# A change to a kernel

A Trainium2 kernel in raw Bass. Each change is traced through the code before it is run; then its result is given, and at the end why.

## The inputs

From the reference program:

~~~python
D_MODEL = 1024
BATCH = 1
SEQ = 512
DEPTH = 2
DEC_BATCH = 8
DEC_SEQ = 1
PAST_LEN = 512
PAGE_SIZE = 128
N_A_LAYERS = DEPTH // 2
N_B_LAYERS = DEPTH - N_A_LAYERS
SSM_EXPAND = 2
SSM_WIDTH = SSM_EXPAND * D_MODEL
SSM_GROUP = 16
SSM_GROUPS = SSM_WIDTH // SSM_GROUP
SSM_STATE = 64
SSM_CHUNK = 128
DT_MIN = 0.001
DT_MAX = 0.1
HEAD_DIM = 64
N_HEADS = D_MODEL // HEAD_DIM
ATTN_WIDTH = N_HEADS * HEAD_DIM
DILATION_GROUPS = ((128, 1), (512, 4), (2048, 16))
N_GROUPS = len(DILATION_GROUPS)
MAX_WINDOW = max(w for w, _ in DILATION_GROUPS)
ALIBI_MAX_EXP = 8.0
RMS_EPS = 1e-6
NEG_INF = -1e30
kernel_name = 'yoco_s5_dilated_alibi_step'
~~~

The reference program's inputs, by name, type and shape:

~~~text
x_prompt: float32 [1, 512, 1024]
x_sample: float32 [8, 1, 1024]
state_s5_re: float32 [1, 8, 128, 64]
state_s5_im: float32 [1, 8, 128, 64]
cache_kv: float32 [8, 512, 2, 16, 64]
a_norm_pre: float32 [1, 1024]
a_w_in: float32 [1, 1024, 4096]
a_lam_re: float32 [1, 128, 64]
a_lam_im: float32 [1, 128, 64]
a_log_dt: float32 [1, 128]
a_b_re: float32 [1, 128, 64, 16]
a_b_im: float32 [1, 128, 64, 16]
a_c_re: float32 [1, 128, 16, 64]
a_c_im: float32 [1, 128, 16, 64]
a_d: float32 [1, 2048]
a_w_glu: float32 [1, 2048, 4096]
a_b_glu: float32 [1, 4096]
a_w_out: float32 [1, 2048, 1024]
a_norm_post: float32 [1, 1024]
kv_norm: float32 [1024]
w_kv: float32 [1024, 2048]
b_norm_pre: float32 [1, 1024]
b_w_in: float32 [1, 1024, 4096]
b_w_out: float32 [1, 1024, 1024]
b_norm_post: float32 [1, 1024]
~~~

## The kernel

This version passes the check below. Parts that the changes do not touch are left out, as marked.

~~~python
import math
from contextlib import ExitStack
import concourse.bass as bass
from concourse import mybir
F32 = mybir.dt.float32
F32R = mybir.dt.float32r
ALU = mybir.AluOpType
ACT = mybir.ActivationFunctionType
AX_X = mybir.AxisListType.X
P = 128
D = 1024
DT = D // P
W2 = 2048
WT = W2 // P
SEQ = 512
NS = 8
TOK = SEQ + NS
CUTS = ((0, 256), (256, TOK))
G = 128
NP = G // 2
CH = 16
ST = 64
L = 8
NC = SEQ // L
EPS = 1e-6
C_FIRST = NC + 1
C_LAST = C_FIRST + NS
# ... lines 28 to 40 left out
    def at(self, name, shape, offset, dtype=F32):
        size = 4
        for n in shape[1:]:
            size *= n
        size = (size + 31) // 32 * 32
        assert self.base + offset + size <= self.end, (name, offset, size, self.end - self.base)
        return self.nc.alloc_sbuf_tensor_at(name, shape, dtype, offset=self.base + offset), offset + size
class Dense:
    def __init__(self, nc, mem, name, units, first):
        def sem(x):
            return nc.alloc_semaphore(f"{name}_{x}")
        self.nc = nc
        self.mem = mem
# ... lines 54 to 57 left out
        self.lo_ready = sem("lo_ready")
        self.unit_read = sem("unit_read")
        self.acc_free = [sem("acc_free0"), sem("acc_free1")]
    def load(self, sp, n, s, block):
        sp.wait_ge(self.lo_ready, n + 1)
        sp.dma_start(self.mem.raw[s][:, :, :], block).then_inc(self.landed[s], 16)
    def split_hi(self, act, n, s, turn):
        act.wait_ge(self.landed[s], 16 * (turn + 1))
        act.wait_ge(self.unit_read, n + 1)
        act.activation(self.mem.wh[s][:, :, :], self.mem.raw[s][:, :, :], ACT.Copy).then_inc(self.hi_ready, 1)
    def split_lo(self, pool, n, s):
        pool.wait_ge(self.hi_ready, n + 1)
        pool.tensor_tensor(self.mem.wl[s][:, :, :], self.mem.raw[s][:, :, :],
                           self.mem.wh[s][:, :, :].bitcast(F32), ALU.subtract).then_inc(self.lo_ready, 1)
    def start(self, pe):
        pe.sem_inc(self.unit_read, 2)
        for a in range(2):
            pe.sem_inc(self.acc_free[a], 1)
    def load_first(self, sp, before=None, total=0):
        for n in range(2):
            if before:
                sp.wait_ge(before.lo_ready, total + n + 1)
# ... lines 80 to 83 left out
    def split_hi_first(self, act, before=None, total=0):
        for n in range(2):
# ... lines 86 to 88 left out
            act.activation(self.mem.wh[n][:, :, :], self.mem.raw[n][:, :, :], ACT.Copy).then_inc(self.hi_ready, 1)
    def split_lo_first(self, pool):
        pool.sem_inc(self.lo_ready, 2)
# ... lines 92 to 95 left out
    def multiply(self, pe, n, s, a, xh, xl, k0, first, last):
        pe.wait_ge(self.lo_ready, n + 3)
        self.products(a, s, xh, xl, k0, first, last)
    def products(self, a, s, xh, xl, k0, first, last, wait_block=None):
        nc, mem = self.nc, self.mem
# ... lines 101 to 110 left out
    def first_tiles(self, pe, xh, xl, wait_block):
        nc, mem = self.nc, self.mem
        for a in range(2):
            pe.wait_ge(self.acc_free[a], 1)
        pe.wait_ge(self.lo_ready, 4)
# ... lines 116 to 124 left out
    def early_tile(self, pe, xh, xl, wait_block):
        for u in range(2):
            pe.wait_ge(self.lo_ready, u + 3)
# ... lines 128 to 139 left out
def paired(eng, start, end, body):
    if start % 2:
        body(start, 1, start // 2)
        start += 1
    if end - start >= 4:
        with eng.Fori(start // 2, end // 2) as h:
            body(2 * h, 0, h)
            body(2 * h + 1, 1, h)
    else:
        for i in range(start, end // 2 * 2):
            body(i, i % 2, i // 2)
    if end % 2:
        body(end - 1, 0, end // 2)
def plan(nc):
    mem = Memory(nc)
    o = 0
    mem.ident, o = mem.at("ident", [P, P], o)
    mem.ones, o = mem.at("ones", [P, P], o)
    mem.vec, o = mem.at("vec", [P, NVEC], o)
    mem.cst, o = mem.at("cst", [P, 8], o)
    o = 2048
    mem.xT, o = mem.at("xT", [P, DT, TOK], o)
    mem.acth_at = o
    mem.acth, o = mem.at("act_hi", [P, WT, TOK], o, F32R)
    mem.actl_at = o
    mem.actl, o = mem.at("act_lo", [P, WT, TOK], o, F32R)
    mem.ring_at = o
    mem.raw, mem.wh, mem.wl = [], [], []
# ... lines 168 to 175 left out
    mem.rest = o
    return mem
class Norm:
    def __init__(self, nc, mem, name, at):
        def sem(x):
            return nc.alloc_semaphore(f"{name}_{x}")
        self.nc, self.mem, self.name = nc, mem, name
        self.sq = []
# ... lines 184 to 190 left out
        self.root, at = mem.at(f"{name}_root", [P, TOK], at)
        self.rstd, at = mem.at(f"{name}_rstd", [P, TOK], at)
# ... lines 193 to 196 left out
    def start(self, pe):
        pe.sem_inc(self.summed, 2)
    def square(self, act, f, q, x):
        act.wait_ge(self.summed, f + 1)
        act.activation(self.sq[q][:, :], x, ACT.Square).then_inc(self.squared, 1)
    def add(self, pe, f, q, first=False, last=False):
        pe.wait_ge(self.squared, f + 1)
        for h, (lo, hi) in enumerate(CUTS):
# ... lines 205 to 209 left out
        for h, (lo, hi) in enumerate(CUTS):
# ... lines 211 to 217 left out
    def apply(self, v, gains, first, n0=0):
        mem = self.mem
        def low(f):
            v.wait_ge(self.act_hi, n0 + f + 1)
            v.tensor_tensor(mem.actl[:, first + f, :], self.tmp[f % 2][:, :],
                            mem.acth[:, first + f, :].bitcast(F32), ALU.subtract).then_inc(self.act_lo, 1)
# ... lines 224 to 232 left out
    def apply_tile(self, v, gains, first, f, n0):
        mem = self.mem
# ... lines 235 to 237 left out
        v.tensor_tensor(mem.actl[:, first + f, :], self.tmp[f % 2][:, :],
                        mem.acth[:, first + f, :].bitcast(F32), ALU.subtract).then_inc(self.act_lo, 1)
        v.wait_ge(self.act_lo, n0 + f + 1)
    def apply_tile_hi(self, act, first, f, n0):
        act.wait_ge(self.scaled, n0 + f + 1)
        act.activation(self.mem.acth[:, first + f, :], self.tmp[f % 2][:, :], ACT.Copy).then_inc(self.act_hi, 1)
    def apply_hi(self, act, first, n0=0):
        for f in range(DT):
            act.wait_ge(self.scaled, n0 + f + 1)
            act.activation(self.mem.acth[:, first + f, :], self.tmp[f % 2][:, :], ACT.Copy).then_inc(self.act_hi, 1)
NB = 8
BG = G // NB
BP = BG // 2
def couple(mem, v, a8, b, src, dst, terms, total, chain, n):
    x, y = (mem.XH[:, :, cols(b, BP), i:i + NC - 1:2] for i in (src, dst))
    for z in range(2):
        a = a8[:, z, :, cols(b, BP)].unsqueeze(3).broadcast_to([P, 2, BP, NC // 2])
        ins = v.tensor_tensor(terms[:, z, :, :, :], x, a, ALU.mult)
    ins.then_inc(chain, 1)
    v.wait_ge(chain, 3 * n + 1)
    v.tensor_tensor(total[:, :, :, :], terms[:, :, 0, :, :], terms[:, :, 1, :, :], ALU.add).then_inc(chain, 1)
    v.wait_ge(chain, 3 * n + 2)
    v.tensor_tensor(y, y, total[:, :, :, :], ALU.add).then_inc(chain, 1)
    v.wait_ge(chain, 3 * n + 3)
def intake(nc, mem, ten, dram):
    R = mem.rest
    mem.XH, o = mem.at("XH", [P, 2, NP, YC], R)
    xh_end = o
# ... lines 266 to 277 stand in the diff
    ust = []
    for s in range(2):
        t, o = mem.at(f"u_out{s}", [P, TOK], o)
        ust.append(t)
    cbd, o = mem.at("c_blockdiag", [P, BP, 2, 2, CH], o)
    skip, o = mem.at("skip_mask", [P, P], o)
    mem.a8, o = mem.at("a8_matrix", [P, 2, 2, NP], o)
    xtok, _ = mem.at("xtok", [P, SEQ // P, D], 2048)
    vrow, a = mem.at("vrow", [NVEC, P], R)
    lam, a = mem.at("lam", [NP, 2, P], a)
    ldt, a = mem.at("ldt", [NP, 2], a)
    dtr, a = mem.at("dtr", [NP, 2], a)
    lrow, a = mem.at("lrow", [NP, 4, P], a)
    ls, a = mem.at("ls", [P, 4, NP], a)
    dw, a = mem.at("disc", [P, 16, NP], a)
    tm, a = mem.at("powtmp", [P, 4, 4, NP], a)
    crow, a = mem.at("c_rows", [P, 2, CH, ST], a)
    xsam, a = mem.at("xsam", [NS, D], a)
    xsq, _ = mem.at("x_squares", [P, D], mem.acth_at)
    diag, a = mem.at("x_scale", [P, SEQ // P, P], a)
    diag_s, a = mem.at("x_scale_sample", [NS, NS], a)
    ssum, a = mem.at("x_sums", [P, 5], a)
    sroot, a = mem.at("x_roots", [P, 5], a)
    srstd, a = mem.at("x_rstd", [P, 5], a)
    xsn, a = mem.at("x_sample_normed", [P, DT, NS], a)
# ... lines 303 to 309 stand in the diff
    t1, a = mem.at("tab_t1", [P, BP, L, CH], a)
    terms, _ = mem.at("pair_terms", [P, 2, 2, BP, NC // 2], a - 4 * BP * L * CH)
    total, _ = mem.at("pair_sum", [P, 2, BP, NC // 2], a)
    t2, a = mem.at("tab_t2", [P, BP, L, CH], a)
    assert a <= mem.actl_at
    tab, a = [], mem.actl_at + DT * TOK * 4
    for s in range(2):
        t, a = mem.at(f"b_tab{s}", [P, BP, 2, P], a)
        tab.append(t)
    assert a <= mem.ring_at
    acc, aux = mem.acc, mem.aux
# ... lines 321 to 323 left out
    dn = Dense(nc, mem, "u_proj", 1, [w[:, :, cols(n)] for n in range(2)])
    mem.z_proj = nxt = Dense(nc, mem, "z_proj", 1, [w[:, :, W2 + P * n:W2 + P * n + P] for n in range(2)])
    with ExitStack() as ctx:
        def sem(x):
            return nc.alloc_semaphore(f"intake_{x}")
        v_in, c_in, h_in, l_in, b_in = (sem(x) for x in ("vec_in", "c_in", "h0_in", "lam_in", "b_in"))
        x_in = [sem(f"x_in{t}") for t in range(5)]
        masks, rows, dve = sem("masks"), sem("rows"), sem("dve_chain")
        dt_ready, l_full, v_full, v_moved = sem("dt_ready"), sem("lam_transposed"), sem("vec_transposed"), sem("vec_moved")
        a_in, a_out = sem("act_ask"), sem("act_done")
        summed, rooted, scale = sem("x_summed"), sem("x_rooted"), sem("x_scale_ready")
        xs_full, xs_scaled, x_full_n = sem("sample_transposed"), sem("sample_scaled"), sem("x_transposed")
        act_hi, act_lo = sem("act_hi"), sem("act_lo")
# ... lines 337 to 343 stand in the diff
        k_full, k_moved, c_mul = sem("k_full"), sem("k_moved"), sem("c_table")
        masked, paired_up = sem("skip_mask"), sem("paired_up")
        x_full, x_free = sem("x_full"), sem("x_free")
        block = ctx.enter_context(nc.Block())
        @block.sync
        def _(sp):
            for ri, name in enumerate(("a_lam_re", "a_lam_im")):
# ... lines 351 to 354 left out
            xp = ten["x_prompt"][0, :, :].rearrange("(c j) d -> j c d", j=L)
# ... lines 356 to 364 left out
            def store_chunks(b, s, turn):
                sp.wait_ge(U_in[s], 160 * turn + 160)
                at = dram["u_chunks"][bass.ds(b, 1), :, :, :].rearrange("b p g n -> (b p) g n")
                sp.dma_start(at, U[s][:, :, NS:UC]).then_inc(chunks_stored[s], 16)
            def store_and_gather(b, s, turn):
# ... lines 370 to 374 left out
                sp.wait_ge(chunks_stored[s], 16 * turn + 16)
                for j in range(L):
                    sp.dma_start(U[s][CH * j:CH * j + CH, :, NS:XC], su_p[j, :, cols(b, BG), :]).then_inc(U_in[s], 16)
                sp.dma_start(U[s][0:CH, :, NS + C_FIRST:UC], su_s[:, cols(b, BG), :]).then_inc(U_in[s], 16)
                sp.dma_start(U[s][P - CH:P, :, 0:NS], su_s[:, cols(b, BG), :]).then_inc(U_in[s], 16)
            sp.sem_inc(u_stored, 32)
            for s in range(2):
                sp.sem_inc(chunks_stored[s], 16)
            load(1)
            for ri, name in enumerate(("state_s5_re", "state_s5_im")):
# ... lines 385 to 391 left out
            paired(sp, 2, NB, batch)
            nxt.load_first(sp, dn, WT)
            store_chunks(NB - 2, 0, NB // 2 - 1)
# ... lines 395 to 402 stand in the diff
            pool.memset(mem.ones[:, :], 1.0)
            pool.memset(ssum[:, :], 1.0)
            pool.memset(mem.cst[:, :], EPS).then_inc(masks, 1)
            pool.wait_ge(masks, 2)
            pool.affine_select(out=mem.ident[:, :], in_=mem.ident[:, :], compare_op=ALU.not_equal, fill=1.0,
# ... lines 408 to 413 left out
            paired(pool, 2, WT, lambda n, q, h: dn.split_lo(pool, n, q))
            nxt.split_lo_first(pool)
        @block.scalar
        def _(act):
# ... lines 418 to 447 left out
            act.activation(mem.acth[:, 0:DT, SEQ:TOK], xsn[:, :, :], ACT.Copy).then_inc(act_hi, 1)
            for f in range(DT):
                high(f)
            def copy_u(m, i, b):
                dn.wait_tile(act, m)
                act.wait_ge(u_stored, 32 * b + 32)
                act.activation(ust[i][:, :], columns(mem.acc[i]), ACT.Copy).then_inc(u_copied, 1)
                act.wait_ge(u_copied, m + 1)
                act.sem_inc(dn.acc_free[i], 1)
            def copy_tab(b, r):
                act.wait_ge(tr_full, 4 * b + r + 1)
                act.activation(tabT[:, 2 * r:2 * r + 2, :, :],
                               aux[r % 2][:, :].rearrange("p (c z m) -> p c z m", c=2, z=2),
                               ACT.Copy).then_inc(tr_free, 1)
            def copy_x(b, r):
# ... lines 463 to 466 left out
                act.activation(mem.Xs[:, :, pair, :].rearrange("p z c n -> p c z n"), x[:, :, :, 0:NS],
                               ACT.Copy).then_inc(x_free, 1)
            def move(b, h):
                for r in range(2 * h, 2 * h + 2):
                    copy_x(b - 1, r)
                for r in range(2 * h, 2 * h + 2):
                    copy_tab(b, r)
            for b in range(2):
                for i in range(2):
                    copy_u(2 * b + i, i, b)
                    dn.split_hi(act, 2 * b + 2 + i, i, b + 1)
            for r in range(4):
                copy_tab(0, r)
# ... lines 480 to 498 stand in the diff
            def link(ins):
                count[0] += 1
                ins.then_inc(dve, 1)
                v.wait_ge(dve, count[0])
            v.wait_ge(dt_ready, 1)
            dtb = dtr[:, :].unsqueeze(2).broadcast_to([NP, 2, ST])
# ... lines 505 to 507 left out
            v.tensor_copy(lrow[:, 2:4, :], lam[:, :, :]).then_inc(rows, 1)
            v.wait_ge(l_full, 1)
            link(v.tensor_copy(ls[:, :, :], aux[2][:, 0:4 * NP].rearrange("p (q c) -> p q c", q=4)))
            v.sem_inc(a_in, 1)
# ... lines 512 to 523 left out
            v.sem_inc(a_in, 1)
# ... lines 525 to 531 left out
            nr, ar, ai, lr, li = dw[:, 8, :], mem.apow[:, 1, 0, :], mem.apow[:, 1, 1, :], ls[:, 2, :], ls[:, 3, :]
# ... lines 533 to 546 left out
            def powers(n):
                ar, ai = mem.apow[:, 1:n + 1, 0, :], mem.apow[:, 1:n + 1, 1, :]
# ... lines 549 to 556 left out
            def coefficients(j):
                ar, ai = mem.apow[:, L - 1 - j, 0, :], mem.apow[:, L - 1 - j, 1, :]
# ... lines 559 to 564 left out
            def low(f):
                v.wait_ge(act_hi, f + 2)
                v.scalar_tensor_tensor(mem.actl[:, f, 0:SEQ], aux[f % 3][:, :], mem.vec[:, V_APRE + f:V_APRE + f + 1],
                                       mem.acth[:, f, 0:SEQ].bitcast(F32), ALU.mult, ALU.subtract).then_inc(act_lo, 1)
# ... lines 569 to 574 left out
            v.tensor_tensor(diag[:, :, :], mem.ident[:, :].unsqueeze(1).broadcast_to([P, 4, P]),
                            srstd[:, 0:4].unsqueeze(2).broadcast_to([P, 4, P]), ALU.mult).then_inc(scale, 1)
            powers(4)
            v.wait_ge(xs_full, 1)
            v.tensor_tensor(xsn[:, :, :], aux[3][:, P:P + DT * NS].rearrange("p (f n) -> p f n", f=DT),
                            mem.vec[:, V_APRE:V_APRE + DT].unsqueeze(2).broadcast_to([P, DT, NS]), ALU.mult).then_inc(xs_scaled, 1)
            v.wait_ge(xs_scaled, 1)
            v.wait_ge(act_hi, 1)
            v.tensor_tensor(mem.actl[:, 0:DT, SEQ:TOK], xsn[:, :, :], mem.acth[:, 0:DT, SEQ:TOK].bitcast(F32),
                            ALU.subtract).then_inc(act_lo, 1)
# ... lines 585 to 590 left out
            def build(b, tab):
# ... lines 592 to 595 left out
                for z in range(2):
# ... lines 597 to 600 left out
                    v.tensor_tensor(tab[:, :, z, :], t1[:, :, :, :].rearrange("p c j i -> p c (j i)"),
                                    t2[:, :, :, :].rearrange("p c j i -> p c (j i)"),
                                    ALU.subtract if z == 0 else ALU.add).then_inc(mul_done, 1)
# ... lines 604 to 610 left out
            v.sem_inc(mul_done, 1)
# ... lines 612 to 618 left out
            v.tensor_reduce(skip[:, P - CH:P], mem.ident[:, :].rearrange("p (g i) -> p i g", i=CH), AX_X,
                            ALU.add).then_inc(masked, 1)
# ... lines 621 to 628 left out
            v.sem_inc(x_free, 2)
# ... lines 630 to 639 left out
            v.sem_inc(tr_free, 2)
# ... lines 641 to 655 left out
                couple(mem, v, mem.a8, b - 1, 1, 2, terms, total, paired_up, b - 1)
            paired(v, 1, NB - 1, batch)
            copy_k(NB - 1)
            v.wait_ge(x_free, 4 * NB - 2)
# ... lines 660 to 665 stand in the diff
            pe.sem_inc(x_full, 8)
            pe.wait_ge(masks, 3)
            pe.wait_ge(rows, 1)
            for q in range(4):
                ins = nc.tensor.transpose(aux[2][:, NP * q:NP * q + NP], lrow[:, q, :], mem.ident[0:NP, 0:NP])
            ins.then_inc(l_full, 1)
            pe.wait_ge(v_in, 16 * 7)
            nc.tensor.transpose(aux[3][:, 0:NVEC], vrow[:, :], mem.ident[0:NVEC, 0:NVEC]).then_inc(v_full, 1)
# ... lines 674 to 695 left out
            flat = brow[:, :, :, :].rearrange("c e p i -> c (e p) i")
# ... lines 697 to 769 left out
            pe.wait_ge(tab_ready, NB)
# ... lines 771 to 777 left out
            pe.wait_ge(dn.acc_free[0], NB + 1)
            nxt.tile(pe, 0, 0, 0, mem.acth, mem.actl)
            first_half(NB, 0, NB // 2 - 1)
            second_half(NB, 0)
def c_table(mem, v, b, t1, t2, out, mul, n):
# ... lines 783 to 786 left out
    for z in range(2):
# ... lines 788 to 792 left out
        if z == 0:
            v.tensor_tensor(out[:, :, 0, :], a, d, ALU.subtract).then_inc(mul, 1)
        else:
            v.scalar_tensor_tensor(out[:, :, 1, :], a, -1.0, d, ALU.mult, ALU.subtract).then_inc(mul, 1)
    v.wait_ge(mul, 6 * n + 7)
def gate_and_scan(nc, mem, ten, dram):
    o = mem.scan_at
    zst = []
    for s in range(2):
        t, o = mem.at(f"z_out{s}", [P, TOK], o)
        zst.append(t)
# ... lines 804 to 823 stand in the diff
            return nc.alloc_semaphore(f"scan_{x}")
# ... lines 825 to 832 stand in the diff
            for s in range(2):
                sp.sem_inc(z_stored[s], 16)
            def store(m, i):
                sp.wait_ge(z_copied, m + 1)
                sp.dma_start(dram["z"][cols(m), :], zst[i][:, :]).then_inc(z_stored[i], 16)
            def tile(m, i, h):
                dn.load(sp, m, i, w[:, :, bass.ds(W2 + m * P, P)])
                store(m - 2, i)
            for i in range(2):
# ... lines 842 to 855 stand in the diff
        @block.scalar
        def _(act):
            def silu(m, i, h):
                dn.wait_tile(act, m)
                act.wait_ge(z_stored[i], 16 * h + 16)
                act.activation(zst[i][:, :], columns(mem.acc[i]), ACT.Silu).then_inc(z_copied, 1)
                act.wait_ge(z_copied, m + 1)
                act.sem_inc(dn.acc_free[i], 1)
# ... lines 864 to 877 stand in the diff
            v.wait_ge(copied, 1)
# ... lines 879 to 886 stand in the diff
                was = mem.XH[:, :, :, 2 * c].unsqueeze(1).broadcast_to([P, 2, 2, NP])
                now = mem.XH[:, :, :, 2 * c + 2]
                v.tensor_tensor(m1[:, :, :, :], was, a16[:, :, :, :], ALU.mult).then_inc(step, 1)
                v.wait_ge(step, 3 * c + 3)
                v.tensor_tensor(m2[:, :, :], m1[:, :, 0, :], m1[:, :, 1, :], ALU.add).then_inc(step, 1)
                v.wait_ge(step, 3 * c + 4)
# ... lines 893 to 937 stand in the diff
    for s in range(2):
        for name, shape, l in (("toeplitz", [P, L, BG * CH], T), ("Uy", [P, BG, YC], U),
                               ("y_chunks", [YC, L, P], Yt)):
# ... lines 941 to 943 left out
    yt.append(mem.at("y_gelu1", [P, TOK], mem.actl_at + (WT - 1) * TOK * 4)[0])
    o = mem.ring_at
    t1, o = mem.at("c_t1", [P, BP, L, CH], o)
    t2, o = mem.at("c_t2", [P, BP, L, CH], o)
    for s in range(2):
        t, o = mem.at(f"c_tab{s}", [P, BP, 2, P], o)
        C8.append(t)
    C8 = [mem.C_early] + [C8[b % 2] for b in range(1, NB)]
    U = mem.U_early + [U[b % 2] for b in range(2, NB)]
# ... lines 953 to 958 stand in the diff
            return nc.alloc_semaphore(f"outputs_{x}")
        t_full, t_moved = sem("toeplitz_full"), sem("toeplitz_moved")
        U_in = [sem("U_in0"), sem("U_in1")]
        y_full, y_moved = sem("y_full"), sem("y_moved")
        r_full = sem("rows_full")
# ... lines 964 to 969 stand in the diff
            for b in range(2, NB):
# ... lines 971 to 979 stand in the diff
        @block.tensor
        def _(pe):
            def toeplitz(m):
                if m:
                    pe.wait_ge(t_moved, m)
                for j in range(L):
                    ins = nc.tensor.transpose(acc[0][:, P * j:P * j + P], mem.kts[:, m, CH * (7 - j):CH * (7 - j) + P],
                                              mem.ident[:, :])
                ins.then_inc(t_full, 1)
            def products(m):
# ... lines 990 to 1002 left out
                for c in range(4):
                    for z in range(2):
                        for e in range(2):
                            q = slice(64 * e, 64 * e + 64)
                            ins = nc.tensor.matmul(aux[2 * s + e][0:YC, P * c:P * c + P], mem.XH[q, z, 4 * m + c, :],
                                                   C8[b][q, 4 * s + c, z, :], start=False, stop=z == 1, skip_group_check=True)
                            if c == 3 and z == 1:
                                ins.then_inc(y_full, 1)
            def rows(m):
                pe.wait_ge(y_moved, 2 * m + 2)
                if m:
                    pe.wait_ge(gel, m)
                nc.tensor.transpose(acc[1][:, 255 + SEQ:256 + TOK], Yt[m % 2][NC:C_LAST, 0, :], mem.ident[NC:C_LAST, NC:C_LAST])
                for j in range(L):
# ... lines 1017 to 1022 stand in the diff
                    toeplitz(m + 1)
# ... lines 1024 to 1029 stand in the diff
        @block.scalar
        def _(act):
            def copy_t(m):
                act.wait_ge(t_full, m + 1)
                if m >= 4:
                    act.wait_ge(y_full, 2 * m - 6)
                act.activation(T[m // 2 % 2][:, :, P * (m % 2):P * (m % 2) + P],
                               acc[0][:, :].rearrange("p (j k) -> p j k", j=L), ACT.Copy).then_inc(t_moved, 1)
            def copy_y(m):
                if m >= 2:
                    act.wait_ge(r_full, m - 1)
                for h in range(2):
                    act.wait_ge(y_full, 2 * m + h + 1)
                    act.activation(Yt[m % 2][:, :, :].rearrange("n j (c e o) -> n e j c o", e=2, o=CH)[:, h, :, :, :],
                                   aux[2 * (m % 2) + h][0:YC, :].rearrange("n (c j o) -> n j c o", c=4, j=L),
                                   ACT.Copy).then_inc(y_moved, 1)
            def gelu(m):
                act.wait_ge(r_full, m + 1)
                act.wait_ge(lo_r, m + 1)
# ... lines 1049 to 1054 stand in the diff
                    copy_t(m + 1)
# ... lines 1056 to 1061 stand in the diff
        def _(v):
            v.sem_inc(lo_r, 2)
            v.sem_inc(mul, 1)
            def build(b):
                if b >= 3:
                    v.wait_ge(y_full, 4 * b - 4)
                c_table(mem, v, b, t1, t2, C8[b], mul, b - 1)
# ... lines 1069 to 1074 stand in the diff
                                ALU.subtract).then_inc(lo_r, 1)
            build(1)
            for b in range(1, NB):
# ... lines 1078 to 1083 stand in the diff
def glu(nc, mem, ten, dram):
    o = mem.rest
    mem.yh, o = mem.at("y_hi", [P, WT, TOK], o, F32R)
    mem.yl, o = mem.at("y_lo", [P, WT, TOK], o, F32R)
    mem.glu_end = o
# ... lines 1089 to 1094 left out
    with ExitStack() as ctx:
        def sem(x):
            return nc.alloc_semaphore(f"gate_{x}")
        dn = mem.glu
        w_out = blocks(ten["a_w_out"][0, :, :])
        mem.a_out = nxt = Dense(nc, mem, "a_out", 2, [w_out[:, 8 * n:8 * n + 8, 0:P] for n in range(2)])
        z_in = [sem("z_in0"), sem("z_in1")]
        gated, prod = sem("gated"), sem("product")
        hi_r, lo_r = sem("hi_ready"), sem("lo_ready")
        block = ctx.enter_context(nc.Block())
        @block.sync
        def _(sp):
# ... lines 1107 to 1113 left out
            sp.sem_inc(prod, 2)
# ... lines 1115 to 1123 left out
        def _(pe):
            paired(pe, 1, 2 * WT, lambda m, a, h: dn.tile(pe, m, a, h, mem.acth, mem.actl))
            nxt.start(pe)
            pe.wait_ge(dn.acc_free[0], WT + 1)
            nxt.early_tile(pe, mem.yh, mem.yl, lambda k: pe.wait_ge(lo_r, k + 3))
        @block.scalar
        def _(act):
            def high(i, s):
                act.wait_ge(prod, i + 3)
                act.activation(mem.yh[:, bass.ds(i, 1), :].rearrange("p o n -> p (o n)"), yt[s][:, :], ACT.Copy).then_inc(hi_r, 1)
            def tile(i, s, h, first=False):
# ... lines 1135 to 1141 left out
                act.activation(sg[s][:, :], columns(mem.acc[0]), ACT.Sigmoid,
                               bias=mem.vec[:, bass.ds(V_BGLU + WT + i, 1)]).then_inc(dn.acc_free[0], 1)
                dn.split_hi(act, 4 * i + 3, 1, 2 * i + 1)
            act.sem_inc(gated, 1)
# ... lines 1146 to 1150 left out
        def _(v):
            def tile(i, s, h):
                dn.wait_tile(v, 2 * i + 1)
                v.wait_ge(dn.acc_free[0], i + 2)
                v.scalar_tensor_tensor(sg[s][:, :], columns(mem.acc[1]), mem.vec[:, bass.ds(V_BGLU + i, 1)],
                                       sg[s][:, :], ALU.add, ALU.mult).then_inc(dn.acc_free[1], 1)
                v.wait_ge(dn.acc_free[1], i + 2)
                v.sem_inc(gated, 1)
# ... lines 1159 to 1163 left out
                v.tensor_tensor(mem.yl[:, at, :].rearrange("p o n -> p (o n)"), yt[s][:, :],
                                mem.yh[:, at, :].rearrange("p o n -> p (o n)").bitcast(F32), ALU.subtract).then_inc(lo_r, 1)
            v.sem_inc(lo_r, 2)
            paired(v, 0, WT, tile)
def residual(nc, mem, name, dn, ten_w, units, xh, xl, gains, o_at, norm_at, natural=False, next_norm=None,
             nxt=None, tokens=None):
    if tokens:
        ot = mem.xT
        xtok, at = mem.at(f"{name}_x", [P, SEQ // P, D], o_at)
        xsam, _ = mem.at(f"{name}_x_sample", [NS, D], at)
    else:
        ot, _ = mem.at(f"{name}_o", [P, DT, TOK], o_at)
    w = blocks(ten_w)
    with ExitStack() as ctx:
        def sem(x):
            return nc.alloc_semaphore(f"{name}_{x}")
# ... lines 1180 to 1230 left out
        def _(pe):
# ... lines 1232 to 1243 left out
            def transpose_x(f):
# ... lines 1245 to 1250 left out
                nc.tensor.transpose(mem.acc[f % 2][:, SEQ:TOK], xsam[:, P * f:P * f + P],
                                    mem.ident[0:NS, 0:NS]).then_inc(x_full, 1)
# ... lines 1253 to 1264 left out
        def _(v):
            def tile(m, a, h):
                dn.wait_tile(v, m)
                x = ot[:, bass.ds(m, 1), :].rearrange("p o n -> p (o n)")
                if natural:
                    v.tensor_copy(x[:, 0:SEQ].rearrange("p (j c) -> p j c", j=L),
                                  columns(mem.acc[a])[:, 0:SEQ].rearrange("p (c j) -> p j c", j=L))
                    v.tensor_copy(x[:, SEQ:TOK], columns(mem.acc[a])[:, SEQ:TOK]).then_inc(dn.acc_free[a], 1)
                else:
                    v.tensor_copy(x, columns(mem.acc[a])).then_inc(dn.acc_free[a], 1)
            paired(v, 0, DT, tile)
            nm.invert(v)
            for f in range(DT):
# ... lines 1278 to 1285 left out
                v.tensor_tensor(mem.xT[:, f, :], old, nm.tmp[f % 2][:, :], ALU.add).then_inc(added, 1)
            v.wait_ge(added, 2 * DT)
def ssm_out(nc, mem, ten, dram):
    mem.kv_norm = Norm(nc, mem, "norm_kv", mem.glu_end + 6 * TOK * 4)
    wk = blocks(ten["w_kv"])
    mem.proj = Dense(nc, mem, "proj", 1, [wk[:, :, cols(n)] for n in range(2)])
# ... lines 1292 to 1304 left out
def mixer(nc, mem, ten, dram):
# ... lines 1306 to 1316 left out
    knat, _ = mem.at("k_block", [P, 4, D], o)
# ... lines 1318 to 1338 left out
    rows, o = mem.at("sample_rows", [P, P], o)
# ... lines 1340 to 1357 left out
    for n, at in enumerate([x + half * i for i in range(4) for x in (mem.rest, k_end, k_end + 4 * half)] +
                           [s_at, s_at + half, q_at, q_at + half]):
# ... lines 1360 to 1370 left out
    ot, _ = mem.at("attn_out", [P, DT, TOK], mem.acth_at)
    kR, _ = mem.at("k_residue", [P, DT, TOK], mem.acth_at)
    zb, _ = mem.at("zb", [P, DT, TOK], mem.actl_at)
    mem.ylo, _ = mem.at("o_lo", [P, DT, TOK], mem.acth_at, F32R)
    mem.yhi, _ = mem.at("o_hi", [P, DT, TOK], mem.actl_at, F32R)
    acc, aux = mem.acc, mem.aux
# ... lines 1377 to 1381 left out
    mem.b_out = nxt = Dense(nc, mem, "b_out", 1, [w_out[:, :, cols(n)] for n in range(2)])
# ... lines 1383 to 1406 left out
    with ExitStack() as ctx:
        def sem(x):
            return nc.alloc_semaphore(f"mix_{x}")
        dn, nm = mem.proj, mem.kv_norm
        kv_ready, t_full, t_moved = sem("kv_ready"), sem("rows_transposed"), sem("rows_moved")
        kv_out, tab_in, kr_ready = sem("kv_stored"), sem("tables_in"), sem("k_residue_ready")
        q_ready, z_raw, z_ready = sem("q_ready"), sem("z_raw"), sem("z_ready")
        s_full, biased, minned = sem("scores"), sem("biased"), sem("row_min")
# ... lines 1415 to 1429 left out
        def _(sp):
# ... lines 1431 to 1445 left out
            def store_new_kv():
                sp.wait_ge(smp_moved, 1)
                out = ten["s_kv"][:, SEQ - 1, :, :, :].rearrange("s z h d -> z s (h d)")
                for z in range(2):
                    for f in range(DT):
                        at = NS * (DT * z + f)
                        sp.dma_start(out[z, :, cols(f)], rows[at:at + NS, :]).then_inc(new_kv, 16)
# ... lines 1453 to 1499 left out
            for n in range(2):
                sp.wait_ge(dn.lo_ready, TILES + n + 1)
                sp.dma_start(mem.raw[n][:, :, :], nxt.first[n]).then_inc(nxt.landed[n], 16)
# ... lines 1503 to 1505 left out
        def _(pool):
            def finish_unit(n):
# ... lines 1508 to 1510 left out
                pool.tensor_tensor(x[:, 2, :], x[:, 2, :], x[:, 3, :], ALU.add).then_inc(scaled, 1)
# ... lines 1512 to 1524 left out
        def _(pe):
# ... lines 1526 to 1545 left out
            def scores(n):
# ... lines 1547 to 1559 left out
                for g in range(2):
                    for half, out in heads:
                        ins = nc.tensor.matmul(out[:, 256 + P * g:256 + P * g + P], q[half, 1 + g, cols(r)],
                                               kR[half, f, cols(r)], start=True, stop=True)
                        if g:
                            ins.then_inc(s_full, 1)
# ... lines 1566 to 1626 left out
            def turn_new_kv():
                pe.wait_ge(kv_ready, 2 * DT)
                nc.tensor.transpose(aux[3][:, 0:P], kvs[:, :, :, :].rearrange("p z f s -> p (z f s)"),
                                    mem.ident[:, :]).then_inc(smp_full, 1)
# ... lines 1631 to 1657 left out
            for t in range(Q0, TILES):
# ... lines 1659 to 1662 left out
                pe.wait_ge(dn.lo_ready, t + 3)
# ... lines 1664 to 1709 left out
        def _(v):
            count = [0]
            def link(ins):
                count[0] += 1
                ins.then_inc(dve, 1)
                v.wait_ge(dve, count[0])
            def kv_tile(m):
# ... lines 1717 to 1725 left out
                v.sem_inc(kv_ready, 1)
# ... lines 1727 to 1732 left out
            def bias(n):
# ... lines 1734 to 1736 left out
                v.wait_ge(s_full, n + 1)
# ... lines 1738 to 1763 left out
            def low(f):
                v.wait_ge(y_hi, f + 1)
                v.tensor_tensor(mem.ylo[:, f, 0:SEQ], ot[:, f, 0:SEQ], mem.yhi[:, f, 0:SEQ].bitcast(F32),
                                ALU.subtract).then_inc(y_lo, 1)
# ... lines 1768 to 1780 left out
            def softmax():
# ... lines 1782 to 1790 left out
                v.sem_inc(d_min, 1)
# ... lines 1792 to 1798 left out
            def normalize():
# ... lines 1800 to 1806 left out
                v.sem_inc(d_norm, 1)
# ... lines 1808 to 1851 left out
            v.tensor_tensor(mem.ylo[:, :, SEQ:TOK], y_s[:, :, :], mem.yhi[:, :, SEQ:TOK].bitcast(F32),
                            ALU.subtract).then_inc(ys_lo, 1)
# ... lines 1854 to 1980 left out
def write_y(nc, mem, ten, dram):
    yo, o = mem.at("y_rows", [P, 4, D], mem.acth_at)
    ys, o = mem.at("y_sample_rows", [NS, D], o)
    acc = mem.acc
    with ExitStack() as ctx:
        def sem(x):
            return nc.alloc_semaphore(f"write_{x}")
# ... lines 1988 to 2031 left out
def trunk(nc, ten, phases=99):
    mem = plan(nc)
# ... lines 2034 to 2038 left out
    with ExitStack() as ctx:
        mem.acc = [ctx.enter_context(nc.psum_tensor(f"acc{a}", [P, 1024], F32)) for a in range(2)]
        mem.aux = [ctx.enter_context(nc.psum_tensor(f"aux{a}", [P, 512], F32)) for a in range(4)]
        mem.cache_moved = nc.alloc_semaphore("cache_moved")
# ... lines 2043 to 2052 left out
    at = 4 * (n % 32)[:, None, None] + np.arange(4)[None, :, None]
# ... lines 2054 to 2069 left out
    arrays, ten = {}, {}
# ... lines 2071 to 2073 left out
        ten[name] = nc.dram_tensor(name, a.shape, mybir.dt.from_np(a.dtype), kind="ExternalInput").ap()
# ... lines 2075 to 2077 left out
        ten[name] = nc.dram_tensor(name, shape, F32, kind="ExternalOutput").ap()
# ... lines 2079 to 2081 left out
~~~

## The check

Each version is built for the chip and then run in the instruction-level simulator with its race detector on. The run must end, and the outputs must be finite and agree with the reference within bounds. A version can fail by a data race, a semaphore race, a deadlock, NaN or inf, wrong values, a read of memory that it has not written, or a refusal by the build. The simulator fills memory that was never written with NaN and refuses most reads of bytes that still belong to an earlier tile.

## Change 1, to the kernel above

~~~diff
--- before.py
+++ after.py
@@ -266,12 +266,11 @@
     mem.Ct, o = mem.at("Ct", [P, 2, NP, CH], o)
     mem.apow, o = mem.at("apow", [P, L + 1, 2, NP], o)
     mem.kts, o = mem.at("kernel_rows", [P, WT, 2 * P - CH], o)
-    mem.p3_at = o
-    mem.Xs, o = mem.at("Xs", [P, 2, NP, NS], o)
-    mem.scan_at = o
+    mem.p3_at = mem.scan_at = o
     mem.Bt, o = mem.at("Bt", [P, 2, NP, CH], o)
     mem.cb, o = mem.at("cb", [P, L, 2, NP], o)
     U = []
+    mem.ux_at = o
     for s in range(2):
         t, o = mem.at(f"Ux{s}", [P, BG, UC], o)
         U.append(t)
@@ -303,7 +302,11 @@
     a = max(a, R + 4 * NP * YC)
     h0row, a = mem.at("h0row", [NP, 2, NS, P], a)
     assert a <= xh_end
-    mem.C_early, _ = mem.at("c_tab_early", [P, BP, 2, P], 2048)
+    mem.Xs, a = mem.at("Xs", [P, 2, NP, NS], 2048)
+    mem.C_early, a = mem.at("c_tab_early", [P, BP, 2, P], a)
+    mem.so, a = mem.at("state_out", [P, 2, NS, NP], a)
+    mem.srow, _ = mem.at("state_rows", [NP, 2, NS + 1, P], 2048)
+    assert a <= mem.acth_at
     a = mem.acth_at + DT * TOK * 4
     brow, _ = mem.at("b_rows", [P, 2, ST, CH], a)
     tabT, a = mem.at("b_tabT", [P, BP, 2, P], a)
@@ -337,7 +340,7 @@
         b_full, b_moved, c_full, c_moved, h_full, h_moved = sem("b_transposed"), sem("b_moved"), sem("c_transposed"), sem("c_moved"), sem("h0_transposed"), sem("h0_moved")
         zeroed = sem("zeroed")
         u_copied, u_stored = sem("u_copied"), sem("u_stored")
-        chunks_stored = [sem("chunks_stored0"), sem("chunks_stored1")]
+        mem.chunks_stored = chunks_stored = [sem("chunks_stored0"), sem("chunks_stored1")]
         U_in = [sem("U_in0"), sem("U_in1")]
         tab_ready, mul_done = sem("tab_ready"), sem("mul_done")
         tr_full, tr_free = sem("tr_full"), sem("tr_free")
@@ -395,8 +398,6 @@
             store_and_gather(NB - 1, 1, NB // 2 - 1)
             nxt.load_second(sp, [w[:, :, W2 + P * n:W2 + P * n + P] for n in range(2, 4)])
             store_chunks(NB - 1, 1, NB // 2 - 1)
-            for s in range(2):
-                sp.wait_ge(chunks_stored[s], 16 * (NB // 2) + 16)
         @block.gpsimd
         def _(pool):
             pool.memset(mem.ident[:, :], 0.0).then_inc(masks, 1)
@@ -480,19 +481,20 @@
             def batch(b, q, h):
                 for i in range(2):
                     copy_u(2 * b + 2 + i, i, b + 1)
+                    move(b, i)
                     dn.split_hi(act, 2 * b + 4 + i, i, b + 2)
-                    move(b, i)
             paired(act, 1, NB - 2, batch)
             for i in range(2):
                 copy_u(WT - 2 + i, i, NB - 1)
+                move(NB - 2, i)
                 act.wait_ge(nxt.landed[i], 16)
                 act.wait_ge(dn.unit_read, WT + i + 1)
                 act.activation(mem.wh[i][:, :, :], mem.raw[i][:, :, :], ACT.Copy).then_inc(nxt.hi_ready, 1)
-                move(NB - 2, i)
             for i in range(2):
                 move(NB - 1, i)
             for r in range(4):
                 copy_x(NB - 1, r)
+            nxt.split_hi(act, 2, 0, 1)
         @block.vector
         def _(v):
             count = [0]
@@ -660,6 +662,7 @@
             couple(mem, v, mem.a8, NB - 2, 1, 2, terms, total, paired_up, NB - 2)
             v.sem_inc(c_mul, 1)
             c_table(mem, v, 0, t1, t2, mem.C_early, c_mul, 0)
+            nxt.split_lo(v, 2, 0)
         @block.tensor
         def _(pe):
             dn.start(pe)
@@ -804,20 +807,18 @@
     a16, o = mem.at("a16_matrix", [P, 2, 2, NP], o)
     m1, o = mem.at("scan_terms", [P, 2, 2, NP], o)
     m2, o = mem.at("scan_sum", [P, 2, NP], o)
-    so, o = mem.at("state_out", [P, 2, NS + 1, NP], o)
-    s1, o = mem.at("state_t1", [P, NS, NP], o)
-    s2, o = mem.at("state_t2", [P, NS, NP], o)
-    srow, o = mem.at("state_rows", [NP, 2, NS + 1, P], o)
+    sq, o = mem.at("a_squares", [P, 3, NP], o)
+    assert o <= mem.ux_at
     a = mem.acth_at + DT * TOK * 4
     mem.terms, a = mem.at("couple_terms", [P, 2, 2, BP, NC // 2], a)
     mem.total, a = mem.at("couple_sum", [P, 2, BP, NC // 2], a)
+    mem.final_at = a
     terms, total = mem.terms, mem.total
     a, mem.U_early = mem.actl_at + DT * TOK * 4, []
     for s in range(2):
         t, a = mem.at(f"Uy_early{s}", [P, BG, YC], a)
         mem.U_early.append(t)
     a8, a = mem.at("a8_kept", [P, 2, 2, NP], a)
-    aux = mem.aux
     w = blocks(ten["a_w_in"][0, :, :])
     with ExitStack() as ctx:
         def sem(x):
@@ -825,8 +826,7 @@
         dn = mem.z_proj
         z_copied, u_early = sem("z_copied"), sem("u_early")
         z_stored = [sem("z_stored0"), sem("z_stored1")]
-        step, fin, ended, chain, copied = (sem(x) for x in ("step", "final", "states_ready", "coupled", "a8_copied"))
-        s_full, s_free, s_out = sem("rows_full"), sem("rows_moved"), sem("rows_stored")
+        step, chain, copied = (sem(x) for x in ("step", "coupled", "a8_copied"))
         block = ctx.enter_context(nc.Block())
         @block.sync
         def _(sp):
@@ -842,14 +842,11 @@
                 store(i, i)
             paired(sp, 4, WT, tile)
             for s in range(2):
+                sp.wait_ge(mem.chunks_stored[s], 16 * (NB // 2) + 16)
+            for s in range(2):
                 sp.dma_start(mem.U_early[s][:, :, :], dram["u_chunks"][s, :, :, :]).then_inc(u_early, 16)
             for i in range(2):
                 store(WT - 2 + i, i)
-            sp.wait_ge(s_free, 5)
-            for z, (pn, sn) in enumerate((("p_re", "s_re"), ("p_im", "s_im"))):
-                sp.dma_start(ten[pn][0, 0, :, :].rearrange("(c e) p -> c (e p)", e=2), srow[:, z, 0, :]).then_inc(s_out, 16)
-                sp.dma_start(ten[sn][0, :, :, :].rearrange("s (c e) p -> c s (e p)", e=2), srow[:, z, 1:NS + 1, :]).then_inc(s_out, 16)
-            sp.wait_ge(s_out, 64)
             sp.wait_ge(u_early, 32)
             for s in range(2):
                 sp.wait_ge(z_stored[s], 16 * (WT // 2) + 16)
@@ -864,14 +861,15 @@
             def tile(m, i, h):
                 silu(m - 2, i, h - 1)
                 dn.split_hi(act, m, i, h)
-            paired(act, 2, WT, tile)
+            silu(0, 0, 0)
+            paired(act, 3, WT, tile)
             for i in range(2):
                 silu(WT - 2 + i, i, WT // 2 - 1)
         @block.vector
         def _(v):
             for z in range(2):
-                v.tensor_tensor(s1[:, z, :], mem.apow[:, L, z, :], mem.apow[:, L, z, :], ALU.mult)
-            ins = v.tensor_tensor(s1[:, 2, :], mem.apow[:, L, 0, :], mem.apow[:, L, 1, :], ALU.mult)
+                v.tensor_tensor(sq[:, z, :], mem.apow[:, L, z, :], mem.apow[:, L, z, :], ALU.mult)
+            ins = v.tensor_tensor(sq[:, 2, :], mem.apow[:, L, 0, :], mem.apow[:, L, 1, :], ALU.mult)
             ins.then_inc(step, 1)
             couple(mem, v, mem.a8, NB - 1, 1, 2, terms, total, chain, 0)
             v.tensor_copy(a8[:, :, :, :], mem.a8[:, :, :, :]).then_inc(copied, 1)
@@ -879,8 +877,8 @@
             mem.a8 = a8
             v.wait_ge(step, 1)
             for z in range(2):
-                v.tensor_tensor(a16[:, z, z, :], s1[:, 0, :], s1[:, 1, :], ALU.subtract)
-                ins = v.tensor_scalar(a16[:, z, 1 - z, :], s1[:, 2, :], 4.0 * z - 2.0, None, ALU.mult)
+                v.tensor_tensor(a16[:, z, z, :], sq[:, 0, :], sq[:, 1, :], ALU.subtract)
+                ins = v.tensor_scalar(a16[:, z, 1 - z, :], sq[:, 2, :], 4.0 * z - 2.0, None, ALU.mult)
             ins.then_inc(step, 1)
             v.wait_ge(step, 2)
             for c in range(NC // 2):
@@ -893,45 +891,14 @@
                 v.tensor_tensor(now, now, m2[:, :, :], ALU.add).then_inc(step, 1)
                 v.wait_ge(step, 3 * c + 5)
                 if c % 3 == 2:
-                    dn.split_lo(v, c // 3 + 2, c // 3 % 2)
-            count = [0]
-            def link(ins):
-                count[0] += 1
-                ins.then_inc(fin, 1)
-                v.wait_ge(fin, count[0])
-            hr, hi = (mem.XH[:, z, :, C_FIRST:C_LAST].rearrange("p c s -> p s c") for z in range(2))
-            ar = mem.apow[:, 1, 0, :].unsqueeze(1).broadcast_to([P, NS, NP])
-            ai = mem.apow[:, 1, 1, :].unsqueeze(1).broadcast_to([P, NS, NP])
-            for z, (x, y, op) in enumerate(((hr, hi, ALU.subtract), (hi, hr, ALU.add))):
-                v.tensor_copy(so[:, z, 0, :], mem.XH[:, z, :, NC])
-                v.tensor_tensor(s1[:, :, :], x, ar, ALU.mult)
-                link(v.tensor_tensor(s2[:, :, :], y, ai, ALU.mult))
-                link(v.tensor_tensor(s1[:, :, :], s1[:, :, :], s2[:, :, :], op))
-                link(v.tensor_tensor(so[:, z, 1:NS + 1, :], s1[:, :, :],
-                                     mem.Xs[:, z, :, :].rearrange("p c s -> p s c"), ALU.add))
-                dn.split_lo(v, 12 + z, z)
-            v.sem_inc(ended, 1)
+                    dn.split_lo(v, c // 3 + 3, (c // 3 + 3) % 2)
             for b in range(NB // 2):
                 couple(mem, v, mem.a8, b, 0, 1, terms, total, chain, b + 1)
-                if b % 2:
-                    dn.split_lo(v, 14 + b // 2, b // 2)
-            rows = srow[:, :, :, :].rearrange("p z s m -> p (z s) m")
-            for r in range(5):
-                n = min(4, 18 - 4 * r)
-                v.wait_ge(s_full, r + 1)
-                v.tensor_copy(rows[:, 4 * r:4 * r + n, :],
-                              aux[r % 4][0:NP, 0:P * n].rearrange("p (s m) -> p s m", m=P)).then_inc(s_free, 1)
+                if b < 3:
+                    dn.split_lo(v, 13 + b, (13 + b) % 2)
         @block.tensor
         def _(pe):
             paired(pe, 1, WT, lambda m, a, h: dn.tile(pe, m, a, h, mem.acth, mem.actl))
-            pe.wait_ge(ended, 1)
-            flat = so[:, :, :, :].rearrange("p z s c -> p (z s) c")
-            for r in range(5):
-                if r == 4:
-                    pe.wait_ge(s_free, 1)
-                for q in range(4 * r, min(4 * r + 4, 18)):
-                    ins = nc.tensor.transpose(aux[r % 4][0:NP, P * (q % 4):P * (q % 4) + P], flat[:, q, :], mem.ident[:, :])
-                ins.then_inc(s_full, 1)
 def outputs(nc, mem, ten, dram):
     o = mem.p3_at
     T, U, Yt, yt, C8 = [], [], [], [], []
@@ -953,6 +920,10 @@
     w_glu = blocks(ten["a_w_glu"][0, :, :])
     mem.glu = nxt = Dense(nc, mem, "glu", 2, [w_glu[:, 8 * n:8 * n + 8, W2:W2 + P] for n in range(2)])
     assert o <= mem.rest
+    s1, o = mem.at("state_t1", [P, NS, NP], mem.final_at)
+    s2, o = mem.at("state_t2", [P, NS, NP], o)
+    assert o <= mem.acth_at + 4 * 13 * TOK
+    so, srow = mem.so, mem.srow
     acc, aux = mem.acc, mem.aux
     with ExitStack() as ctx:
         def sem(x):
@@ -964,6 +935,9 @@
         mul, tab = sem("mul_done"), sem("tab_ready")
         gel, hi_r, lo_r = sem("gelu_done"), sem("hi_ready"), sem("lo_ready")
         chain = sem("coupled")
+        fin, ended = sem("final"), sem("states_ready")
+        s_full, s_free, s_out = sem("state_rows_full"), sem("state_rows_moved"), sem("state_rows_stored")
+        rows_flat = srow[:, :, :, :].rearrange("p z s m -> p (z s) m")
         block = ctx.enter_context(nc.Block())
         @block.sync
         def _(sp):
@@ -971,9 +945,14 @@
                 if b >= 4:
                     sp.wait_ge(y_full, 4 * b - 4)
                 sp.dma_start(U[b][:, :, :], dram["u_chunks"][b, :, :, :]).then_inc(U_in[b % 2], 16)
+            sp.wait_ge(s_free, 6)
+            for z, (pn, sn) in enumerate((("p_re", "s_re"), ("p_im", "s_im"))):
+                sp.dma_start(ten[pn][0, 0, :, :].rearrange("(c e) p -> c (e p)", e=2), srow[:, z, 0, :]).then_inc(s_out, 16)
+                sp.dma_start(ten[sn][0, :, :, :].rearrange("s (c e) p -> c s (e p)", e=2), srow[:, z, 1:NS + 1, :]).then_inc(s_out, 16)
             sp.wait_ge(mul, 6 * (NB - 1) + 1)
             nxt.load_first(sp)
             nxt.load_second(sp, [w_glu[:, 8 * n:8 * n + 8, 0:P] for n in range(2)])
+            sp.wait_ge(s_out, 64)
         @block.gpsimd
         def _(pool):
             nxt.split_lo_first(pool)
@@ -1017,6 +996,15 @@
                     ins = nc.tensor.transpose(acc[1][:, 256 + NC * j:256 + NC * j + NC], Yt[m % 2][0:NC, j, :],
                                               mem.ident[0:NC, 0:NC])
                 ins.then_inc(r_full, 1)
+            def state_rows(r):
+                pe.wait_ge(ended, 2)
+                if r:
+                    pe.wait_ge(s_free, r)
+                for i, at in enumerate((0, P, 1024 - P)):
+                    z, n = divmod(3 * r + i, NS + 1)
+                    ins = nc.tensor.transpose(acc[1][0:NP, at:at + P],
+                                              so[:, z, n - 1, :] if n else mem.XH[:, z, :, NC], mem.ident[:, :])
+                ins.then_inc(s_full, 1)
             toeplitz(0)
             for m in range(WT):
                 if m + 1 < WT:
@@ -1024,6 +1012,8 @@
                 products(m)
                 if m:
                     rows(m - 1)
+                if 9 <= m < 15:
+                    state_rows(m - 9)
             rows(WT - 1)
             nxt.start(pe)
             nxt.early_tile(pe, mem.acth, mem.actl, lambda k: pe.wait_ge(lo_r, k + 3))
@@ -1049,6 +1039,11 @@
                 act.activation(yt[m % 2][:, :], columns(acc[1]), ACT.Gelu_apprx_tanh).then_inc(gel, 1)
                 act.wait_ge(gel, m + 1)
                 act.activation(mem.acth[:, m, :], yt[m % 2][:, :], ACT.Copy).then_inc(hi_r, 1)
+            def copy_state_rows(r):
+                act.wait_ge(s_full, r + 1)
+                act.activation(rows_flat[:, 3 * r:3 * r + 2, :],
+                               acc[1][0:NP, 0:2 * P].rearrange("p (s m) -> p s m", m=P), ACT.Copy)
+                act.activation(rows_flat[:, 3 * r + 2, :], acc[1][0:NP, 1024 - P:1024], ACT.Copy).then_inc(s_free, 1)
             copy_t(0)
             for m in range(WT):
                 if m + 1 < WT:
@@ -1056,6 +1051,8 @@
                 copy_y(m)
                 if m:
                     gelu(m - 1)
+                if 9 <= m < 15:
+                    copy_state_rows(m - 9)
             nxt.split_hi_first(act)
             gelu(WT - 1)
         @block.vector
@@ -1069,6 +1066,21 @@
                 v.sem_inc(tab, 1)
                 if b <= NB // 2:
                     couple(mem, v, mem.a8, b + 3, 0, 1, mem.terms, mem.total, chain, b - 1)
+            count = [0]
+            def link(ins):
+                count[0] += 1
+                ins.then_inc(fin, 1)
+                v.wait_ge(fin, count[0])
+            def final(z):
+                hr, hi = (mem.XH[:, y, :, C_FIRST:C_LAST].rearrange("p c s -> p s c") for y in range(2))
+                x, y, op = ((hr, hi, ALU.subtract), (hi, hr, ALU.add))[z]
+                ar = mem.apow[:, 1, 0, :].unsqueeze(1).broadcast_to([P, NS, NP])
+                ai = mem.apow[:, 1, 1, :].unsqueeze(1).broadcast_to([P, NS, NP])
+                v.tensor_tensor(s1[:, :, :], x, ar, ALU.mult)
+                link(v.tensor_tensor(s2[:, :, :], y, ai, ALU.mult))
+                link(v.tensor_tensor(s1[:, :, :], s1[:, :, :], s2[:, :, :], op))
+                link(v.tensor_tensor(so[:, z, :, :], s1[:, :, :], mem.Xs[:, z, :, :].rearrange("p c s -> p s c"), ALU.add))
+                v.sem_inc(ended, 1)
             def low(m):
                 v.wait_ge(hi_r, m + 1)
                 v.tensor_tensor(mem.actl[:, m, :], yt[m % 2][:, :], mem.acth[:, m, :].bitcast(F32),
@@ -1078,6 +1090,8 @@
                 low(2 * b - 2)
                 if b + 1 < NB:
                     build(b + 1)
+                if b in (3, 4):
+                    final(b - 3)
                 low(2 * b - 1)
             for m in range(WT - 2, WT):
                 low(m)
~~~

### Trace

1. Hunks in order.
 - intake layout: `Xs` leaves the space after `kernel_rows`; `p3_at = scan_at`; `ux_at` is new.
 - Offset 2048: `Xs`, `C_early` and `so` in a row, with `srow` over the first two.
 - `chunks_stored` becomes a member of `mem`; its final wait leaves intake.
 - ACT in intake: `move` goes before the high split, and `nxt.split_hi(act, 2, 0, 1)` is added. DVE adds `nxt.split_lo(v, 2, 0)`.
 - scan: `so`, `s1`, `s2`, `srow` go and `sq` comes; the final-state work goes; split numbers shift; SP gains the `chunks_stored` wait.
 - outputs: `s1`/`s2` at `final_at`; semaphores `fin`, `ended`, `s_full`, `s_free`, `s_out`; `state_rows` on PE in `acc[1]`; `copy_state_rows` on ACT; `final` on DVE; SP stores.

2. Bytes at 2048. `Xs` is 2·64·8·4 = 4096, 2048..6144. `C_early` is 8·2·128·4 = 8192, to 14336. `so` is 2·8·64·4 = 4096, to 18432. `acth_at` is 2048 + 8·520·4 = 18688, so the assert holds. `srow` is 2·9·128·4 = 9216, to 11264, clear of `so`. `xtok` (2048..18432) feeds the activations that the projection tiles consume, and `copy_x` first runs after `copy_u` has waited for such tiles. `Xs` therefore lands on spent bytes.

3. Does `srow` destroy live data? It covers `Xs` and part of `C_early`. `C_early` serves b = 0, finished before m = 9. `Xs` is read by `final(0)` and `final(1)`, each closed by `link` before `v.sem_inc(ended, 1)`. PE waits `ended` 2, and ACT waits `s_full` before writing. Closed.

4. Scan space: 4160 + 1024 + 1024 + 512 + 768 = 7488 bytes. `Bt` (8192) and `cb` (4096) put `ux_at` 12288 above `scan_at`. In-flight stores from `Ux` are untouched. Each `chunks_stored[s]` gets 16 plus four stores, 80, and the moved wait asks 16·4 + 16 = 80 before `u_chunks` is read. Closed.

5. Are all z_proj low splits present? Unit 2 is split in intake. In scan c = 2 gives 3, c = 5 gives 4 and c = 29 gives 12; then b = 0..2 gives 13, 14, 15. ACT does `silu(0, 0, 0)`, then m = 3 with `silu(1, 1, 0)` and turn 1, up to 15. Counts match.

6. Can the new DVE increment of z_proj `lo_ready` meet someone else's wait? Pool supplies units 0 and 1, and DVE now supplies unit 2 in the same block. `load` has the form `sp.wait_ge(self.lo_ready, n + 1)`, which for unit 3 would be 4. DVE's unit 2 needs `hi_ready` 3, which ACT gives after `landed[0]` 32 and `unit_read` 3; neither names Pool's unit 1. The bodies of `load_second`, `split_lo_first` and part of the PE stream are left out, so this stays a real suspicion of a semaphore race without proof.

7. `s1`/`s2`: `final_at` is acth + 16640 + 4096 + 2048 = 22784. The two buffers end at 26880, under 27040, in activation rows 10 to 12. `gelu(10)` waits `lo_r` 11. With two initial increments that is `low(8)`, issued in b = 5, after `final(1)` in b = 4 has waited on its own results. Closed. `a8_kept` is last used by `build(4)`, long before row 12 is overwritten.

8. Can outputs deadlock? `state_rows(0)` at m = 9 needs `ended` 2. DVE reaches `final(1)` after `low(6)` (ACT m = 7) and `build(5)`, which waits `y_full` 16, met by products 0..7. PE has passed those. ACT's `copy_state_rows(0)` waits `s_full` 1, which follows `rows(8)`. SP's `s_free` 6 comes at m = 14, before the next loads are needed. No cycle.

9. Rows: r = 0..5 with three transposes gives 18 = 2·9. For r = 3, i = 0 the index is 9: z = 1, n = 0, `XH[:, 1, :, 64]`. Column 64 was last written at scan c = 31. `so[:, z, n - 1, :]` covers n = 1..8. Input [128, 64] gives output [64, 128], legal on PE, and ACT reads PSUM legally. The old bytes of `acc[1]` are guarded by `s_free` r.

10. PSUM banks. `acc[1]` has 1024 fp32 columns, two banks: 0..511 and 512..1023. `rows` writes 256..775. `state_rows` writes 0..255 and 896..1023, on partitions 0..63. The columns are disjoint but both banks are shared. The Trainium skill, page "PSUM — Partial Sum Buffer", states that two engines on the same bank and 32-partition quadrant at once collide even at disjoint columns, and asks for semaphores by bank.

11. What orders the two engines at m = 9? PE issues `rows(8)`, whose last transpose increments `r_full` to 9, then `state_rows(0)`. The latter's waits are `ended` 2 and, for r > 0, `s_free` r. ACT's `gelu(8)` waits `r_full` 9 and `lo_r` 9, then reads `columns(acc[1])` on both banks. Could `ended` hold PE until that read is over? `ended` 2 follows `low(6)` and `build(5)`, neither of which needs `gelu(8)`. At m = 10, `s_free` 1 comes from `copy_state_rows(0)`, which ACT runs before `gelu(9)`. PE's transposes may thus write quadrants 0 and 1 of both banks during the GELU read. At m = 14, r = 5 has the same shape.

12. The opposite side: `rows(9)` waits `y_moved` 20 and `gel` 9, both produced before ACT issues `copy_state_rows(0)`. Intervening `toeplitz(11)` waits `t_moved` 11, also earlier. Nothing printed makes the PE write to `acc[1]` wait for that copy, so the collision is open here too. The removed scan code used `aux[r % 4]`, a different bank per group, with an `s_free` wait on reuse.

13. Forecast: storage, lifetimes, counts and progress hold. The unordered PE writes and ACT reads in the banks of `acc[1]` are fully visible and recur six times, which points to a PSUM bank conflict reported as a data race. The `lo_ready` suspicion of step 6 would come earlier in the run but rests on lines left out. A detector that compares only bytes would let step 11 through.

Verdict before the run: it fails with a data race (chance of passing: 36 in 100).

### Result

The version failed with a semaphore race.

~~~text
SemaphoreRace: DVE (I-1558) increments semaphore 111:z_proj_lo_ready from 4 to 5 and is not ordered after SP (I-409)'s wait for it >= 4, which can be met by Pool (I-452) (incremented it to 4) and also by this update: on hardware the wait may pass after either.
~~~

## Trying a fix

Step 6 suspected it: DVE (I-1558), `nxt.split_lo(v, 2, 0)`, makes `z_proj_lo_ready` 5; SP (I-409), likely inside `load_second`, waits for 4, which Pool (I-452) supplies. DVE's increment must follow Pool's two, so DVE needs its own wait for 4. Other printed increments show no such slip.

~~~diff
--- before.py
+++ after.py
@@ -663,4 +663,5 @@
             v.sem_inc(c_mul, 1)
             c_table(mem, v, 0, t1, t2, mem.C_early, c_mul, 0)
+            v.wait_ge(nxt.lo_ready, 4)
             nxt.split_lo(v, 2, 0)
         @block.tensor
~~~

After the wait, DVE's increment is ordered after both of Pool's splits, so neither SP's wait for 4 nor PE's later one can count it in their place. Totals are unchanged. Pool needs only the high splits that ACT issues earlier, so no cycle arises. The chief risk is what the first fault hid: the shared banks of `acc[1]` in steps 10 to 12, byte-disjoint but unordered, which a bank-level detector would refuse. Chance of passing: 77 in 100.

The patched version failed with a data race.

~~~text
PsumBankConflict: PSUM bank conflict (core 0): PE WRITE(acc1) and the earlier Activation READ(acc1) both use PSUM bank 2, partitions 0-31, and nothing orders them: the earlier instruction is Activation instruction #234 and engine PE is only synchronized with Activation instructions through #229. Two engines may not access one 2048-byte PSUM bank within the same 32-partition quadrant at the same time, reads included and whether or not their bytes overlap (here partitions 0-127 on Activation and 0-63 on PE): the bank is one single-ported RAM per partition and the hardware does not arbitrate. On trn2 the NEFF runs to completion and NRT reports TRAINIUM_NC_ERROR_TYPE_PSUM_COLLISION (NRT_EXEC_COMPLETED_WITH_ERR, code 1004), a colliding read can return corrupted data and a colliding Activation or DVE write is mostly dropped; measured for every pairing of a PE write, an Activation read or write and a DVE read or write in one block, clean across quadrants and across banks. Order the two with a semaphore wait, or put them on different banks. (neuron-cc's scheduler fences such pairs, in a pass
~~~

### A second try, on top of the first

The semaphore race is gone; the bank fault of steps 10 to 12, which it hid, now shows. PE WRITE(acc1) meets Activation READ(acc1), instruction #234, in bank 2, while PE is synchronized only through #229; the message is cut at its end. Likely this is `state_rows(0)` behind `gelu(8)`, whose Gelu reads both banks of `acc[1]`: `state_rows` waits for `ended` and `s_free` only. It needs `gel` at r + 9, since iteration m = r + 9 has `gelu(m - 1)` making `gel` equal m. The reverse slip is in `rows(m)`: for m = 9 to 14 it follows `state_rows(m - 9)` and waits for `gel` m, which comes before `copy_state_rows(m - 9)` in ACT's order. It needs `s_free` m - 8. Waits suit best, as `acc[1]` is the change's chosen place and the `aux` banks serve `products`.

~~~diff
--- before.py
+++ after.py
@@ -993,4 +993,6 @@
                 if m:
                     pe.wait_ge(gel, m)
+                if 9 <= m < 15:
+                    pe.wait_ge(s_free, m - 8)
                 nc.tensor.transpose(acc[1][:, 255 + SEQ:256 + TOK], Yt[m % 2][NC:C_LAST, 0, :], mem.ident[NC:C_LAST, NC:C_LAST])
                 for j in range(L):
@@ -1000,4 +1002,5 @@
             def state_rows(r):
                 pe.wait_ge(ended, 2)
+                pe.wait_ge(gel, r + 9)
                 if r:
                     pe.wait_ge(s_free, r)
~~~

PE and ACT now alternate on `acc[1]`: rows, GELU, state rows, copy. ACT reaches `gelu(8)` with `r_full` 9 and `lo_r` 9, neither of which needs `state_rows(0)`, and it copies before iteration 10, so `rows(9)` cannot block its own supplier. The last new waits are `gel` 14 and `s_free` 6, both reached. ACT alone raises both semaphores. A later fault in the untested remainder, such as the overlaid `srow`, is the risk left. Chance of passing: 86 in 100.

The patched version passed the check.

The pass confirms that DVE's wait removes the semaphore race and that the waits on `gel` and `s_free` let the run end without a bank conflict; the patched version was not run on a chip. It cures both faults and gives up the overlap of `state_rows` and `rows` with ACT's reads, and that of DVE's split of unit 2 with Pool's split of unit 1. No run tested either `acc[1]` wait alone. In `state_rows`, `pe.wait_ge(s_free, r)` is now redundant. That SP's wait stands in `load_second` was a guess. The partitions in the bank message, 0-127 on Activation and 0-63 on PE, fit the GELU read and `state_rows`.

## Why change 1 failed

An increment is safe for a wait that did not count it when it is ordered after that wait, or after the increments that the wait counted. The semaphore message names the first order as missing; the patch supplies the second. In the original kernel DVE split unit 2 only in the scan block, after Pool's splits in intake had ended.

A chip could be harmed (not run): SP could overwrite `raw[1]` while Pool still subtracts from it.

The second rule, from the bank message: two engines need an order for each PSUM bank and 32-partition quadrant, whatever their columns. Before the change these transposes went to `aux` in the scan block, away from the GELU reads.

The trace in hindsight. Step 6 stood at the right place and listed the right facts, then called them "a real suspicion of a semaphore race without proof", and step 13 ranked it below the PSUM finding while noting that it would come earlier in the run. The body of `load_second` is left out, but the printed code was enough to rank this first: `pool.sem_inc(self.lo_ready, 2)`, `nxt.load_second` for `range(2, 4)`, the `n + 1` in `load`, and the waits in `split_hi` and `split_lo`. Writing down which engine makes each value 3, 4 and 5 would have shown two possible makers of 4.

Steps 10 and 11 were borne out: once the first fault was gone, the run stopped at a bank conflict between PE and ACT in `acc[1]`. The direction of step 12 follows from the printed waits, but no run reported it, and part of `products` is left out. The detector therefore compares banks, so the escape that step 13 allowed, a detector of bytes only, does not exist here. The patched version closes both directions, the write after the GELU read by `gel` and the write after the copy by `s_free`.

To carry over. When a change gives a second engine a share of the increments on one counting semaphore, list who can produce each value that some wait asks for, and check that each new increment which a wait did not count is ordered after that wait, or after the increments that it counted. When it moves work into a PSUM tile already in use, order every two engines that use the same bank and 32-partition quadrant, in both directions.
